# A change to a kernel

A Trainium2 kernel in raw Bass. Each change is traced through the code before it is run; then its result is given, and at the end why.

## The inputs

From the reference program:

~~~python
D_MODEL = 1024
BATCH = 1
SEQ = 128
DEPTH = 2
DEC_BATCH = 1
DEC_SEQ = 256
PAST_LEN = 128
GRID_W = 64
N_HEADS_NA = 8
HEAD_DIM_NA = 64
WIN_H = 8
WIN_W = 16
N_HEADS_MLA = 8
QK_NOPE_DIM = 64
QK_ROPE_DIM = 32
V_HEAD_DIM = 64
Q_LORA_RANK = 256
KV_LORA_RANK = 128
D_NA = N_HEADS_NA * HEAD_DIM_NA
D_MLA = N_HEADS_MLA * V_HEAD_DIM
D_MIX = D_NA + D_MLA
PROJ_SPLITS = (D_NA, 2 * D_NA, 3 * D_NA, 3 * D_NA + Q_LORA_RANK, 3 * D_NA + Q_LORA_RANK + KV_LORA_RANK)
D_IN_PROJ = 3 * D_NA + Q_LORA_RANK + KV_LORA_RANK + QK_ROPE_DIM
N_EXPERTS = 16
N_EXPERT_GROUPS = 4
EXPERTS_PER_GROUP = N_EXPERTS // N_EXPERT_GROUPS
GROUP_SCORE_K = 2
TOP_K = 2
D_EXPERT = 512
ROPE_THETA = 10000.0
RMS_EPS = 1e-6
Q_BLOCK = 128
NA_SCALE = HEAD_DIM_NA ** -0.5
MLA_SCALE = (QK_NOPE_DIM + QK_ROPE_DIM) ** -0.5
kernel_name = 'natten_mla_grouped_moe_prefix_dit'
~~~

The reference program's inputs, by name, type and shape:

~~~text
x_prompt: float32 [1, 128, 1024]
x_sample: float32 [1, 256, 1024]
cache_nat_k: float32 [1, 2, 128, 8, 64]
cache_nat_v: float32 [1, 2, 128, 8, 64]
cache_mla_ckv: float32 [1, 2, 128, 128]
cache_mla_krope: float32 [1, 2, 128, 32]
c: float32 [1, 1024]
c_ctx: float32 [1024]
norm1_g: float32 [2, 1024]
norm2_g: float32 [2, 1024]
w_ada: float32 [2, 1024, 6144]
b_ada: float32 [2, 6144]
w_in: float32 [2, 1024, 1952]
q_norm_g: float32 [2, 256]
w_uq: float32 [2, 256, 768]
kv_norm_g: float32 [2, 128]
w_ukv: float32 [2, 128, 1024]
rpb: float32 [2, 8, 15, 31]
w_out: float32 [2, 1024, 1024]
w_router: float32 [1024, 16]
b_router: float32 [16]
w_gate: float32 [2, 16, 1024, 512]
w_up: float32 [2, 16, 1024, 512]
w_down: float32 [2, 16, 512, 1024]
final_norm_g: float32 [1024]
~~~

## The kernel

This version passes the check below. Parts that the changes do not touch are left out, as marked.

~~~python
import numpy as np
import concourse.bass as bass
from concourse import mybir
from contextlib import ExitStack
P = 128
D = 1024
KD = D // P
CTX, LAT = 128, 256
TOK = CTX + LAT
NT = TOK // P
DEPTH = 2
HEADS, HD = 8, 64
ROPE = 32
QKD = HD + ROPE
RANK_Q, RANK_KV = 256, 128
D_NA = HEADS * HD
REST = RANK_Q + RANK_KV + ROPE
PAST = 128
GRID = 64
WIN_H, WIN_W = 8, 16
RPB_ROWS, RPB_COLS = 2 * WIN_H - 1, 2 * WIN_W - 1
E_ALL, GROUPS, E_GROUP = 16, 4, 4
F = 512
CAP, MAIN, TAIL = 96, 64, 32
SPARE = (2, 6)
FIXED = 3
BIG = 4
SORTED = E_ALL - FIXED
# ... lines 29 to 44 stand in the diff
NA_SCALE = HD ** -0.5
MLA_SCALE = QKD ** -0.5
SEGS = ((0, CTX, 0), (CTX, TOK, 1))
ADA_EARLY = 4
IT_REST, IT_V, IT_QK, IT_KOUT, IT_KC, IT_CQT, IT_CKVT, IT_KRT = 0, 3, 6, 14, 15, 16, 18, 19
IT_QM, IT_VM, IT_KM, IT_QMT, ITEMS = 20, 26, 30, 38, 46
UNITS = 24
OUT_DMAS = 4
COND_COLS = 32
MOD_AT = 128
LOGIT_AT = 384
ADA_PIECES = 12
ADA_ROUNDS = 3
POOL_LAT = (3, 6)
POOL_XN = (7,)
C_ID, C_TRI, C_ONE, C_MASK, C_COS, C_SIN, C_FOLD, C_SUM, C_SLOT, C_E, C_SUM_LAT, C_J, C_STEP, C_IOTA, C_TOKEN, C_PLACE, C_AT, C_TIE, C_RANK, C_N = (
    0, 128, 256, 384, 448, 512, 576, 584, 600, 616, 632, 648, 656, 681, 777, 783, 789, 803, 817, 831)
def is_spare(u):
    return u >= AHEAD
def slots_of(u):
    return CAP if is_spare(u) or u >= FIXED and RANK_AT.index(u) < BIG else MAIN
class Steps:
    def __init__(self, eng, sem):
        self.eng, self.sem, self.n = eng, sem, 0
# ... lines 69 to 73 left out
class Loads:
    def __init__(self):
        self.table, self.holder, self.landed = {}, {}, [0] * NSMALL
        self.spare, self.tenants = {}, {}
    def add(self, key, places, release):
# ... lines 79 to 81 left out
        self.landed[places[0]] += 32 if places[0] in SPLIT else 16
# ... lines 83 to 101 left out
def plan_loads():
    t = Loads()
    for l in range(DEPTH):
        first = (ADA_PIECES + 8 + 4 * UNITS_E) * l
# ... lines 106 to 116 left out
        for n, (kind, i, half) in enumerate(expert_order()):
            release = freed["d" if kind == "d" else "gu", i, half]
            t.add((kind, l, i, half), ROUND[n % len(ROUND):n % len(ROUND) + 1], release)
            t.tenants[l, ROUND[n % len(ROUND)]] = release
# ... lines 121 to 134 left out
def build(nc, a, outs, scratch, h_rows, y_rows):
    f32, i32 = mybir.dt.float32, mybir.dt.int32
    ALU, ACT, AX = mybir.AluOpType, mybir.ActivationFunctionType, mybir.AxisListType
    with ExitStack() as ctx:
        arena = ctx.enter_context(nc.sbuf_tensor("arena", [P, 53104], f32))
# ... lines 140 to 145 left out
        def tiles(ap, n):
            return ap.rearrange("p (a b) -> p a b", a=n)
        ring = take(BASE_SMALL * SMALL)
        loads = plan_loads()
        xT = tiles(take(KD * TOK), KD)
        hT_flat = take(KD * TOK)
        hT = tiles(hT_flat, KD)
        wide = take(KD * TOK)
        xn = tiles(wide, KD)
        tokx = tiles(wide, NT)
        qtok = tiles(wide[:, 0:NT * HEADS * QKD], NT)
        extra = take(4 * SMALL)
# ... lines 158 to 163 left out
        probT0 = wide[:, 0:1024].rearrange("p (u n) -> p u n", u=2)
# ... lines 165 to 168 left out
        cqT = tiles(probs_flat[:, 2016:2016 + 2 * TOK], 2)
        latent_in = take(8 * P)
        ckvT, krT = latent_in[:, 0:4 * P], latent_in[:, 4 * P:8 * P]
        small_rows = take(1024)
        ckvn = tiles(small_rows[:, 0:4 * P], 4)
        kr = tiles(small_rows[:, 4 * P:4 * P + 4 * QKD], 4)
        cond = small_rows[:, 992:1008].rearrange("p (k s) -> p k s", k=8)
        cond_e = small_rows[:, 1008:1024]
        latent_and_rows = take(HEADS * TOK + HEADS * 4 * P + 4 * D_NA + 512)
        latent_flat = latent_and_rows[:, 0:9216]
        ada_rows = latent_and_rows[:, 9216:9728]
        qmT = tiles(latent_flat[:, 0:HEADS * TOK], HEADS)
        kmT = tiles(latent_flat[:, 3072:3072 + HEADS * 4 * P], HEADS)
        vm = tiles(latent_flat[:, 7168:7168 + 4 * D_NA], 4)
        bias_flat = take(HEADS * 6 * GRID)
        bias = tiles(bias_flat, HEADS)
        k_out = take(D_NA)
        late_squares = tiles(latent_flat[:, 3072:6144], KD)
        hg = tiles(latent_flat[:, 3072:3072 + KD * CAP], KD)
        gated = [latent_flat[:, 3840 + 768 * i:4608 + 768 * i] for i in range(2)]
        silu = latent_flat[64:128, 5376:6144]
        th = latent_flat[0:64, 5376:6144]
# ... lines 191 to 197 stand in the diff
        second_hot = tiles(latent_flat[:, 5376:5664], NT)
# ... lines 199 to 206 stand in the diff
        y_hi, y_lo = end_hi, end_lo
        spot_hot = tiles(latent_flat[:, 3840:4416], 2 * NT)
        unit_val = latent_flat[:, 4416:4704].rearrange("p (j w u) -> p j w u", j=2 * NT, w=2)
        above = tiles(latent_flat[:, 4704:4854], 2 * NT)
        unit_hot = tiles(latent_flat[:, 4854:4998], 2 * NT)
        consts = take(C_N)
        ident = consts[:, C_ID:C_ID + P]
        tri = consts[:, C_TRI:C_TRI + P]
        ones = consts[:, C_ONE:C_ONE + P]
        mask = consts[:, C_MASK:C_MASK + GRID]
        cos = tiles(consts[:, C_COS:C_COS + 64], 2)
        sin = tiles(consts[:, C_SIN:C_SIN + 64], 2)
        e_idx = consts[:, C_E:C_E + E_ALL]
        rank_at = consts[:, C_AT:C_AT + SORTED]
        tie = consts[:, C_TIE:C_TIE + SORTED]
        rank_no = consts[:, C_RANK:C_RANK + SORTED]
        j_idx = consts[:, C_J:C_J + sum(SPARE)]
        steps = consts[:, C_STEP:C_STEP + UNITS_E + 1]
        iota = consts[:, C_IOTA:C_IOTA + CAP]
        token_no = consts[:, C_TOKEN:C_TOKEN + 2 * NT]
        place_no = consts[:, C_PLACE:C_PLACE + 2 * NT]
        fold = consts[:, C_FOLD:C_FOLD + 8].rearrange("p (g s) -> p g s", g=4)
# ... lines 229 to 234 left out
        kvg = tiles(take(2 * P), 2)
        rstd = take(P)
        mod = take(96).rearrange("p (c k s) -> p c k s", c=6, k=KD)
        gain = take(32).rearrange("p (n k s) -> p n k s", n=2, k=KD)
        eps = take(1)
        stat = take(6)
        rstat = vec[:, 2, 58:64]
        neg_max = take(4)
        sums = take(8)
        rsum = take(4)
        last_w = rstat[:, 0:NT]
        rope_t = ada_rows[:, 0:256]
        part_logits = ada_rows[:, 0:TOK]
        w_rg = ada_rows[:, 0:KD * COND_COLS].rearrange("p (k s e) -> p k s e", k=KD, s=2)
        rstd_sb = tiles(k_out[:, 0:TOK], NT)
        eps_wide = vec[:, 2, 64:65]
        warm = vec[:, 2, 65:66]
        pad = bias_flat[:, 0:RPB_ROWS * GRID]
        rt = tiles(take(10 * 48), 10)
        work = take(2 * sum(SPARE) * E_ALL)
        cmp = work[:, 0:4 * 48]
        rsum_rows = tiles(work[:, 0:2 * P], 2)
        group_hot = tiles(take(12), NT)
        shift_w, shift_row = rt[:, 8, 0:2 * E_ALL], rt[:, 9, :]
        cum = [take(E_ALL + 8) for _ in range(2)]
        spare_t = work
        slot_base, cap_e = take(E_ALL), take(E_ALL)
        sort = latent_flat[:, 5664:5664 + 3 * SORTED * SORTED + 4 * SORTED]
        last_two = latent_flat[:, 5286:5286 + 4 * NT].rearrange("p (j c) -> p j c", c=2)
        above_e, at_rank, spread_e = (sort[:, SORTED * SORTED * i:SORTED * SORTED * i + SORTED * SORTED].rearrange("p (e r) -> p e r", e=SORTED)
                                      for i in range(3))
        key, rank_e, order_f = (sort[:, 3 * SORTED * SORTED + SORTED * i:3 * SORTED * SORTED + SORTED * i + SORTED] for i in range(3))
        pick = vec[:, 2, 24:24 + 6 * NT]
        w_tok = vec[:, 2, 42:42 + 2 * NT]
        ctl_f = vec[:, 2, 48:50 + sum(SPARE)]
        ctl = ctx.enter_context(nc.sbuf_tensor("ctl", [P, 2 + sum(SPARE)], i32))
        order = ctx.enter_context(nc.sbuf_tensor("order", [P, SORTED], i32))
        row_i = ctx.enter_context(nc.sbuf_tensor("row_i", [P, 2 * UNITS_E], i32))
        psum = ctx.enter_context(nc.psum_tensor("psum", [P, 8, 512], f32))
        bank = [psum[:, b, :] for b in range(8)]
        def sem(name):
            return ctx.enter_context(nc.semaphore(name))
        consts_in, rows_in, x_in, router_in, pad_in = (sem(n) for n in ("consts_in", "rows_in", "x_in", "router_in", "pad_in"))
        cache_in = sem("cache_in")
        pad_zero, rpb_stored, bias_in, bias_ready, kr_zero = (sem(n) for n in (
            "pad_zero", "rpb_stored", "bias_in", "bias_ready", "kr_zero"))
        x_ps, x_evac = sem("x_ps"), sem("x_evac")
        vec_ps, vec_ready, cond_ready, eps_ready = sem("vec_ps"), sem("vec_ready"), sem("cond_ready"), sem("eps_ready")
        cond_exp = sem("cond_exp")
        cond_zero, ada_ps, ada_rows_ready, fold_ps = sem("cond_zero"), sem("ada_ps"), sem("ada_rows_ready"), sem("fold_ps")
        slot_full = [sem(f"slot_full{i}") for i in range(NSMALL)]
        slot_free = sem("slot_free")
# ... lines 287 to 302 left out
        h_stored, y_filled = sem("h_stored"), sem("y_filled")
        first_ps, first_copied = sem("first_ps"), sem("first_copied")
# ... lines 305 to 307 left out
        xg_in, y_out = [sem(f"xg_in{i}") for i in range(2)], [sem(f"y_out{i}") for i in range(2)]
        xg_spare, y_spare = [sem(f"xg_spare{l}") for l in range(DEPTH)], [sem(f"y_spare{l}") for l in range(DEPTH)]
        spare_in = [[sem(f"spare_in{l}_{c}") for c in range(2)] for l in range(DEPTH)]
        xt_ps, hg_act, hg_dve, gu_ps, tanh_ready, silu_ready, hid_ready = (sem(n) for n in (
            "xt_ps", "hg_act", "hg_dve", "gu_ps", "tanh_ready", "silu_ready", "hid_ready"))
# ... lines 313 to 315 left out
        act_step, dve_step = sem("act_step"), sem("dve_step")
# ... lines 317 to 324 left out
            if prev >= 0:
                eng.wait_ge(s, ITEMS // 2 * l + prev // 2 + 1)
        def item_wait(eng, l, j):
            eng.wait_ge(item_act if j % 2 == 0 else item_dve, ITEMS // 2 * l + j // 2 + 1)
        def slot(key):
            p = loads.at(key)[0]
            return ring[:, p * SMALL:p * SMALL + 2 * SMALL]
        def key_rows(key):
            return 2 if key[0] == "d" else 4
        def small(key):
            p = loads.at(key)[0]
            if p < BASE_SMALL:
                flat = ring[:, p * SMALL:p * SMALL + SMALL]
            elif p < BASE_SMALL + 4:
                flat = extra[:, (p - BASE_SMALL) * SMALL:(p - BASE_SMALL + 1) * SMALL]
            else:
                flat = {12: bias_flat, 13: wide, 16: latent_flat}[p][:, 0:SMALL]
            return tiles(flat, key_rows(key))
        def parts(key):
            p = loads.at(key)[0]
            if p not in SPLIT:
                return [small(key)]
# ... lines 347 to 353 stand in the diff
            return w[k % 4 // n][:, k % n, :]
        def down_row(w, c):
            return w[0][:, c % 2, :] if len(w) == 1 else w[c % 2][:, 0, :]
        def freed_before(l, u):
            return (ADA_PIECES + 8) * (l + 1) + 4 * (UNITS_E * l + u)
        def spread_at(n):
            return 4 if n else 0
        def sums_in(n):
            return bank[2] if n and n % 2 == 0 else bank[6]
        def ada_in(l, r):
            return bank[0] if l and r == 0 else bank[7]
        def mod_in(l, r):
            return bank[3] if l and r == 0 else bank[6]
        def squares(n):
            return late_squares if n % 2 else hT
        def normed(n):
            return hT if n % 2 else xn
        def thirds(x):
            return x.rearrange("p (g n) -> p g n", g=NT)
        def lat_on_pool(n, k):
            return n > 0 and n % 2 == 0 and k in POOL_LAT
        def lat_wait(eng, n, k):
            def done(pool):
                return sum(lat_on_pool(m, j) == pool for m in range(n + 1) for j in range(KD) if m < n or j <= k)
            pool = lat_on_pool(n, k)
            eng.wait_ge(h_lat_pool if pool else h_lat, done(pool))
        def xn_on_pool(n, k):
            return n % 2 == 1 and k in POOL_XN
        def xn_wait(eng, n, k):
            def done(pool):
                return sum(xn_on_pool(m, j) == pool for m in range(n + 1) for j in range(KD) if m < n or j <= k)
            pool = xn_on_pool(n, k)
            eng.wait_ge(xn_pool if pool else xn_ready, done(pool))
        def two_banks(b):
            return psum[:, b:b + 2, :].rearrange("p a n -> p (a n)")
        def unit_of(l, u):
            return UNITS_E * l + u
        def spares(o):
            first = AHEAD + sum(SPARE[0:o])
            return list(range(first, first + SPARE[o]))
        def rows_landed(eng, q):
            l, u = divmod(q, UNITS_E)
            if not is_spare(u):
                eng.wait_ge(xg_in[u % 2], 16 * ((E_ALL // 2 - 1 + u % 2) * l + u // 2 + u % 2))
            else:
                eng.wait_ge(xg_spare[l], 16 * (u - AHEAD + 1))
# ... lines 400 to 408 stand in the diff
        def y_of(q):
            l, u = divmod(q, UNITS_E)
            if l == DEPTH - 1 and u == LAST[0]:
# ... lines 412 to 420 stand in the diff
                two = key[0] != "d"
                return spare_in[key[1]][0 if two else 1], (64 if two else 32) * (key[2] - AHEAD + 1)
            return slot_full[p], full
        def pass_over(eng, owned):
            for s, at, share in owned:
                if at:
                    eng.wait_ge(s, at)
                eng.sem_inc(s, share)
        def overflow(eng, owned, body):
            used = eng.value_load(ctl[0:1, 0:1], min_val=0, max_val=1)
            with eng.If(used > 0):
                body(0)
                more = eng.value_load(ctl[0:1, 1:2], min_val=0, max_val=1)
                with eng.If(more > 0):
                    body(1)
                with eng.Else():
                    pass_over(eng, owned(1))
            with eng.Else():
                pass_over(eng, [(s, at, share * sum(SPARE) // SPARE[0]) for s, at, share in owned(0)])
        def overflow_last(eng, body, again):
            used = eng.value_load(ctl[0:1, 0:1], min_val=0, max_val=1)
            with eng.If(used > 0):
# ... lines 443 to 450 left out
        def _(sp):
            sp.dma_start(consts, a["consts"]).then_inc(consts_in, 16)
            sp.dma_start(tokx[:, 0, :], a["x_prompt"][0, :, :]).then_inc(x_in, 16)
            sp.dma_start(tokx[:, 1:3, :], a["x_sample"].rearrange("b (t p) d -> p (b t) d", p=P)).then_inc(x_in, 16)
            def load(key, dst, src):
                _, need, _ = loads.at(key)
                if need:
                    sp.wait_ge(slot_free, need)
                sp.dma_start(dst, src).then_inc(landed_at(key)[0], 16)
            def load_rows(key, src):
                _, need, _ = loads.at(key)
                if need:
                    sp.wait_ge(slot_free, need)
                dsts = parts(key)
                n = key_rows(key) // len(dsts)
                for i, dst in enumerate(dsts):
                    sp.dma_start(dst, src[:, n * i:n * i + n, :]).then_inc(landed_at(key)[0], 16)
            def cols(w, l, lo, hi):
                return w[l, :, lo:hi].rearrange("(k p) n -> p k n", p=P)
            def ada_weights(l, j):
                r, i = divmod(j, 4)
                src = a["w_ada"][l, 2 * P * i:2 * P * i + 2 * P, 2048 * r:2048 * r + 2048]
                load(("ada", l, j), tiles(slot(("ada", l, j)), 2), src.rearrange("(k p) n -> p k n", p=P))
            def expert_rows(w, l, e, half, n):
                src = w[l, bass.ds(e, 1), :, :].rearrange("a (p k) n -> p (a k) n", p=P)
                return src[:, n * half:n * half + n, :]
# ... lines 477 to 482 stand in the diff
                    load_rows(("d", l, u, half), expert_rows(a["w_down"], l, e, half, 2))
            for l in range(DEPTH):
                if l == 0:
                    for j in range(ADA_EARLY):
                        ada_weights(l, j)
                load(("rest", l), tiles(slot(("rest", l))[:, 0:KD * REST], KD), cols(a["w_in"], l, 3 * D_NA, 3 * D_NA + REST))
                load(("v", l), tiles(slot(("v", l)), KD), cols(a["w_in"], l, 2 * D_NA, 3 * D_NA))
                load(("q", l), tiles(slot(("q", l)), KD), cols(a["w_in"], l, 0, D_NA))
                load(("k", l), tiles(slot(("k", l)), KD), cols(a["w_in"], l, D_NA, 2 * D_NA))
                load(("uq", l), tiles(slot(("uq", l))[:, 0:2 * HEADS * QKD], 2), cols(a["w_uq"], l, 0, HEADS * QKD))
                load(("ukv", l), tiles(slot(("ukv", l))[:, 0:D], 1), cols(a["w_ukv"], l, 0, D))
                for j in range(ADA_EARLY, ADA_PIECES):
                    ada_weights(l, j)
                for i in range(2):
                    load(("out", l, i), tiles(slot(("out", l, i)), KD), cols(a["w_out"], l, 512 * i, 512 * i + 512))
                sp.wait_ge(o_ready, UNITS * (l + 1) + 1)
                sp.wait_ge(out_free, l + 2)
                gate_up_weights(l, 0, 0)
                gate_up_weights(l, 1, 1)
                down_weights(l, 0, 0)
                gate_up_weights(l, 2, 2)
                down_weights(l, 1, 1)
                down_weights(l, 2, 2)
                sp.wait_ge(htok_ps, 2 * NT * (l + 1))
                sp.wait_ge(ordered, l + 1)
                def ranked(u):
                    at = RANK_AT.index(u)
                    return sp.value_load(order[0:1, at:at + 1], min_val=0, max_val=E_ALL - 1)
                before = ranked(FIXED)
                gate_up_weights(l, FIXED, before)
                for u in range(FIXED + 1, AHEAD):
                    e = ranked(u)
                    gate_up_weights(l, u, e)
                    down_weights(l, u - 1, before)
                    before = e
                down_weights(l, AHEAD - 1, before)
                def spare_loads(o):
                    for u in spares(o):
                        k = sp.value_load(ctl[0:1, 2 + u - AHEAD:3 + u - AHEAD], min_val=0, max_val=E_ALL - 1)
                        gate_up_weights(l, u, k)
                        down_weights(l, u, k)
                    sp.wait_ge(slot_free, freed_before(l, spares(o)[-1] + 1))
                    sp.wait_ge(y_spare[l], 16 * sum(SPARE[0:o + 1]))
                if l == DEPTH - 1:
                    break
                sp.wait_ge(routed, l + 1)
                overflow(sp, lambda o: [], spare_loads)
                for i in range(2):
                    sp.wait_ge(y_out[i], 16 * (E_ALL - SUMMED) // 2 * (l + 1))
                sp.wait_ge(slot_free, max(loads.last(l, p) for p in END_PLACES) + 1)
                for t in range(NT):
                    sp.dma_start(y_hi[:, t, :], y_rows.ap()[P * t:P * t + P, :]).then_inc(y_hi_in[t], 16)
                    sp.dma_start(y_lo[:, t, :], y_rows.ap()[TOK + P * t:TOK + P * t + P, :]).then_inc(y_lo_in[t], 16)
# ... lines 536 to 538 left out
            def end_loads(again):
                for t in range(NT):
                    sp.dma_start(end_hi[:, t, :], y_rows.ap()[P * t:P * t + P, :]).then_inc(y_hi_in[t], 16)
                    sp.dma_start(end_lo[:, t, :], y_rows.ap()[TOK + P * t:TOK + P * t + P, :]).then_inc(y_lo_in[t], 16)
            def end_stores(again):
                for t in range(NT):
                    sp.wait_ge(y_ready, NT * again + t + 1)
                    dst = outs[0][0, :, :] if t == 0 else outs[1][0, P * (t - 1):P * t, :]
                    sp.dma_start(dst, end_lo[:, t, :]).then_inc(stored_y, 16)
            def spares_first(o):
                if o == 0:
                    sp.wait_ge(stored_y, 16 * NT)
                spare_loads(o)
            def end_again():
                end_loads(1)
                end_stores(1)
                sp.wait_ge(stored_y, 32 * NT)
            sp.wait_ge(slot_free, loads.last(DEPTH - 1, GAIN_ROW_PLACE) + 1)
            sp.dma_start(gain_row, a["final_norm_g"].partition_broadcast(P)).then_inc(gain_in, 16)
            for i in range(2):
                sp.wait_ge(y_out[i], 16 * (E_ALL - SUMMED) // 2 * DEPTH)
            sp.wait_ge(slot_free, max(loads.last(DEPTH - 1, p) for p in END_PLACES) + 1)
            end_loads(0)
            end_stores(0)
            sp.wait_ge(routed, DEPTH)
            overflow_last(sp, spares_first, end_again)
            sp.wait_ge(out_free, DEPTH + 1)
            sp.wait_ge(stored_y, 16 * NT)
        @block.gpsimd
        def _(pool):
# ... lines 569 to 628 left out
            biases(0)
            pool.wait_ge(x_evac, KD)
            for c in range(2):
                pool.dma_start(y_rows.ap()[TOK * c:TOK * c + TOK, :].rearrange("(p a) d -> p (a d)", p=P),
                               xT.rearrange("p k n -> p (k n)")).then_inc(y_filled, 16)
            for l in range(DEPTH):
                item_wait(pool, l, IT_KRT)
                pool.tensor_copy(kmT[HD:QKD, :, :], krT[HD:QKD, :].unsqueeze(1).to_broadcast([ROPE, HEADS, 4 * P])).then_inc(kr_spread, 1)
                item_wait(pool, l, IT_KOUT)
                pool.dma_start(outs[2][0, l, :, :, :].rearrange("p h d -> p (h d)"), k_out).then_inc(stored, 16)
                pool.dma_start(outs[3][0, l, :, :, :].rearrange("p h d -> p (h d)"), vtok[:, 0, :]).then_inc(stored, 16)
                pool.dma_start(outs[4][0, l, :, :], ckvn[:, 0, :]).then_inc(stored, 16)
                pool.dma_start(outs[5][0, l, :, :], kr[:, 0, HD:QKD]).then_inc(stored, 16)
                pool.wait_ge(stored, 16 * OUT_DMAS * l + 16 * OUT_DMAS)
                pool.sem_inc(out_free, 1)
                def gather(u):
                    q = unit_of(l, u)
                    landed = xg_in[u % 2]
                    if is_spare(u):
                        landed = xg_spare[l]
                        pool.wait_ge(xt_ps, q)
                        pool.wait_ge(gu_ps, q)
# ... lines 651 to 657 stand in the diff
                                            bass.IndirectOffsetOnAxis(ap=row_i[0:slots_of(u), u:u + 1], axis=0),
                                            bounds_check=TOK - 1, oob_is_err=False).then_inc(landed, 16)
                def scatter(u):
                    q = unit_of(l, u)
                    pool.wait_ge(y_act, q + 1)
                    pool.wait_ge(y_dve, q + 1)
                    taken = y_out[u % 2]
                    if is_spare(u):
                        taken = y_spare[l]
                        if u > AHEAD:
                            pool.wait_ge(taken, 16 * (u - AHEAD))
                    pool.indirect_dma_start(y_rows.ap(), bass.IndirectOffsetOnAxis(ap=row_i[0:slots_of(u), UNITS_E + u:UNITS_E + u + 1], axis=0),
                                            y_of(q)[0:slots_of(u), :], None,
                                            bounds_check=2 * TOK - 1, oob_is_err=False).then_inc(taken, 16)
                modulate(2 * l + 1)
                pool.wait_ge(y_filled, 32)
                pool.wait_ge(second_ready, l + 1)
                pool.wait_ge(h_stored, 16 * NT * (l + 1))
# ... lines 676 to 683 stand in the diff
                    units = spares(o)
                    for i in range(-2, len(units)):
                        if i + 2 < len(units):
                            gather(units[i + 2])
                        if i >= 0:
                            scatter(units[i])
                    pool.wait_ge(y_spare[l], 16 * sum(SPARE[0:o + 1]))
                def end_gates(again):
                    for t in range(NT):
                        pool.wait_ge(y_mixed, 2 * NT * l + NT * again + t + 1)
                        pool.wait_ge(row_ready, 4)
                        pool.tensor_tensor(end_hi[:, t, :], end_hi[:, t, :], gate_row[end_token(t)], ALU.mult).then_inc(mix_gated, 1)
                if l + 1 < DEPTH:
                    pool.wait_ge(routed, l + 1)
                    overflow(pool, lambda o: [], spare_rows)
                    modulate(2 * l + 2)
                    caches(l + 1)
                    biases(l + 1)
                else:
                    end_gates(0)
                    pool.wait_ge(routed, l + 1)
                    overflow_last(pool, spare_rows, lambda: end_gates(1))
        def copy_out(eng, l, parity, lo, hi, dst, width=512, parts=P, scale=None, start=lambda i: 0):
# ... lines 707 to 752 left out
        def _(pe):
# ... lines 754 to 817 left out
                    ins = nc.tensor.matmul(out[:, m, :, :], ada_rows[:, P * m:P * m + P], fold, start=True, stop=True)
                ins.then_inc(fold_ps, 1)
            def slots_T(q, frees=False):
                rows_landed(pe, q)
                if q:
                    pe.wait_ge(hg_act, q)
                    pe.wait_ge(hg_dve, q)
                n = slots_of(q % UNITS_E)
                x = x_of(q % UNITS_E)[0:n, :].rearrange("t (p k) -> t k p", k=KD)
                for k in range(KD):
                    ins = nc.tensor.transpose(bank[4 + k // 4][:, CAP * (k % 4):CAP * (k % 4) + n], x[:, k, :], ident[0:n, 0:n])
                    if frees and k == 0:
                        ins.then_inc(slot_free, 1)
                ins.then_inc(xt_ps, 1)
            def first_rows(l):
                n = slots_of(0)
                pe.wait_ge(first_hot_ready, l + 1)
                for t in range(NT):
                    pe.wait_ge(htok_ready, 2 * NT * l + 2 * t + 2)
                    for half in range(2):
                        ins = nc.tensor.matmul(bank[6 + half][0:n, :], first_hot[:, t, 0:n], htok[t][:, 512 * half:512 * half + 512],
                                               start=(t == 0), stop=(t == NT - 1))
# ... lines 840 to 846 stand in the diff
            def second_list(l):
                pe.wait_ge(second_hot_ready, l + 1)
                for t in range(NT):
                    ins = nc.tensor.matmul(bank[4][0:CAP, 0:1], second_hot[:, t, :], token_no[:, t:t + 1], start=(t == 0), stop=(t == NT - 1))
                ins.then_inc(second_ps, 1)
            def row_lists(l):
                pe.wait_ge(hots_ready, l + 1)
                for j in range(2 * NT):
                    ins = nc.tensor.matmul(bank[5][0:CAP, 160:160 + 2 * UNITS_E], spot_hot[:, j, :],
                                           unit_val[:, j, :, :].rearrange("p w u -> p (w u)"), start=(j == 0), stop=(j == 2 * NT - 1))
                ins.then_inc(rows_ps, 1)
            def last_rows(l):
                pe.wait_ge(last_hot_ready, l + 1)
                for t in range(NT):
                    ins = nc.tensor.transpose(bank[7][:, P * t:P * t + P], last_hot[:, t, :], ident)
                ins.then_inc(last_ps, 1)
            def gate_up(l, u, frees=False, between=None):
                q = unit_of(l, u)
                b = 2 * (q % 2)
                pe.wait_ge(hg_act, q + 1)
                pe.wait_ge(hg_dve, q + 1)
                if q >= 2:
# ... lines 869 to 902 left out
            def hidden_T(q, frees):
# ... lines 904 to 912 left out
                for c in range(2 if slots_of(q % UNITS_E) == CAP else 0):
# ... lines 914 to 941 left out
            def gate_rows():
                pe.wait_ge(diag_ready, 2)
                pe.wait_ge(hid_ready, unit_of(DEPTH - 1, LAST[0]) + 1)
                for n in range(4):
# ... lines 946 to 948 left out
                    nc.tensor.matmul(bank[(0, 1, 7, 0)[n]], ones, gate_row[s][:, 512 * half:512 * half + 512],
# ... lines 950 to 958 left out
            def end_products(again):
# ... lines 960 to 962 left out
                for t in range(NT):
# ... lines 964 to 969 left out
                    for half in range(2):
                        c = slice(512 * half, 512 * half + 512)
                        ins = nc.tensor.matmul(bank[b + half], last_sel[:, P * t:P * t + P], y_sb[s][:, c], start=False, stop=True)
                    ins.then_inc(acc_ps, 1)
            used = {}
            def experts(l, units, steady=True, ends=False):
# ... lines 976 to 982 left out
                for i, u in enumerate(units):
                    gate_up(l, u, frees=steady and i >= 2, between=x_early if ends and u == LAST[1] else None)
# ... lines 985 to 998 left out
                    if ends and u == LAST[0]:
                        gate_rows()
                if units[-1] == LAST[1] and l + 1 < DEPTH:
# ... lines 1002 to 1010 left out
            def combine(l):
                last = unit_of(l, LAST[1])
                pe.wait_ge(y_act, last + 1)
                pe.wait_ge(y_dve, last + 1)
                def pair(k):
                    nc.tensor.matmul(bank[SUM_BANK[k]][:, 0:TOK], y_sb[0][:, P * k:P * k + P], last_sel, start=True, stop=False)
# ... lines 1017 to 1043 left out
            def layer(l):
# ... lines 1045 to 1130 left out
                wkv = slot(("ukv", l))[:, 0:D].rearrange("p (h two d) -> p h two d", h=HEADS, two=2)
# ... lines 1132 to 1273 left out
                def owned(o):
                    q, n = unit_of(l, spares(o)[0]), SPARE[o]
                    return [(xt_ps, q, n), (gu_ps, q, n), (ht_ps, q, n), (down_ps, q, n), (slot_free, freed_before(l, spares(o)[0]), 4 * n)]
# ... lines 1277 to 1284 left out
                with pe.Else():
# ... lines 1286 to 1291 left out
                    pe.wait_ge(y_act, UNITS_E * (l + 1))
                    pe.wait_ge(y_dve, UNITS_E * (l + 1))
# ... lines 1294 to 1297 left out
        def _(act):
# ... lines 1299 to 1309 left out
            def norm(n):
# ... lines 1311 to 1314 left out
                    elif n:
                        act.wait_ge(scat_done, 8 * (n // 2 - 1) + k + 1)
                    nc.scalar.activation(squares(n)[:, k, :], xT[:, k, :], ACT.Square).then_inc(sq_ready, 1)
                act.wait_ge(ss_ps, n + 1)
                nc.scalar.activation(rstd[0:32 * NT, :], sums_in(n)[0:32 * NT, 256:256 + P], ACT.Sqrt, bias=eps_wide[0:32 * NT, :], scale=1024.0 / D).then_inc(std_ready, 1)
                if n and n % 2 == 0:
                    copy_rows(n // 2, 0)
                if n % 2:
                    act.wait_ge(part_ps, n // 2 + 1)
                    nc.scalar.activation(part_logits, bank[0][:, 0:TOK], ACT.Copy).then_inc(part_rows, 1)
                    load_table(ACT.Exp)
            def modulate(l, i):
                act.wait_ge(mod_ready, 2 * l + 1 + i)
                for k in range(KD):
                    if lat_on_pool(2 * l + i, k):
                        continue
                    xn_wait(act, 2 * l + i, k)
                    nc.scalar.activation(hT[:, k, CTX:TOK], normed(2 * l + i)[:, k, CTX:TOK], ACT.Identity, bias=mod[:, 3 * i, k, 1:2],
                                         scale=gain[:, i, k, 1:2]).then_inc(h_lat, 1)
            def copy_slots(q):
                if q % UNITS_E == 0:
                    l = q // UNITS_E
                    n = slots_of(0)
# ... lines 1338 to 1344 stand in the diff
                    for c, done in ((0, hg_act), (4, hg_dve)):
                        nc.scalar.activation(hg[:, c:c + 4, 0:n], bank[6 + c // 4][:, 0:4 * CAP].rearrange("p (k n) -> p k n", k=4)[:, :, 0:n],
                                             ACT.Copy).then_inc(done, 1)
                    return
                n = slots_of(q % UNITS_E)
                nc.scalar.activation(hg[:, 0:4, 0:n], bank[4][:, 0:4 * CAP].rearrange("p (k n) -> p k n", k=4)[:, :, 0:n],
                                     ACT.Copy).then_inc(hg_act, 1)
            def gate_tanh(q):
                b = 2 * (q % 2)
                act.wait_ge(gu_ps, q + 1)
                if q:
                    act.wait_ge(silu_ready, q)
                n = 8 * slots_of(q % UNITS_E)
                nc.scalar.activation(th[:, 0:n], two_banks(b)[0:64, 0:n], ACT.Tanh, scale=0.5).then_inc(tanh_ready, 1)
            def hidden_copy(q):
                act.wait_ge(ht_ps, q + 1)
                n = slots_of(q % UNITS_E)
                nc.scalar.activation(hidT[:, :, 0:n], bank[6][:, 0:4 * CAP].rearrange("p (c n) -> p c n", c=4)[:, :, 0:n],
                                     ACT.Copy).then_inc(hidT_ready, 1)
            def y_copy(q):
                act.wait_ge(down_ps, q + 1)
                y_taken(act, q)
                y = y_of(q)
                ins = nc.scalar.activation(y[0:MAIN, 0:512], bank[6][0:MAIN, :], ACT.Copy)
                for j in range(2 if slots_of(q % UNITS_E) == CAP else 0):
                    ins = nc.scalar.activation(y[MAIN:CAP, 256 * j:256 * j + 256], bank[7][TAIL * j:TAIL * j + TAIL, 0:256], ACT.Copy)
                ins.then_inc(y_act, 1)
            def experts(l, units, ends=False):
                copy_slots(unit_of(l, units[0]))
                for i, u in enumerate(units):
# ... lines 1375 to 1385 left out
                    if ends and u == LAST[0]:
                        for n in range(4):
                            s, half = divmod(n, 2)
                            act.wait_ge(row_ps, n + 1)
                            nc.scalar.activation(gate_row[s][:, 512 * half:512 * half + 512], bank[(0, 1, 7, 0)[n]], ACT.Copy).then_inc(row_ready, 1)
# ... lines 1391 to 1395 left out
            def end_scales(again):
# ... lines 1397 to 1401 left out
                for t in range(NT):
# ... lines 1403 to 1405 left out
                    nc.scalar.activation(stat[:, 3 + t:4 + t], stat[:, t:t + 1], ACT.Sqrt, bias=eps, scale=1.0 / D).then_inc(end_std, 1)
            st = Steps(act, act_step)
            for l in range(DEPTH):
# ... lines 1409 to 1459 left out
                for j in range(2 * NT):
                    act.wait_ge(htok_ps, 2 * NT * l + j + 1)
                    nc.scalar.activation(htok[j // 2][:, 512 * (j % 2):512 * (j % 2) + 512], bank[j % 4], ACT.Copy).then_inc(htok_ready, 1)
                    if j % 2:
                        act.wait_ge(htok_ready, 2 * NT * l + j + 1)
                        t = j // 2
                        act.dma_start(h_rows.ap()[P * t:P * t + P, :], htok[t]).then_inc(h_stored, 16)
# ... lines 1467 to 1489 left out
        def _(dve):
# ... lines 1491 to 1545 left out
            def router_weights(l):
# ... lines 1547 to 1549 left out
                prod = work[:, 0:KD * COND_COLS]
# ... lines 1551 to 1586 left out
            def route(l):
# ... lines 1588 to 1632 left out
                do(v.scalar_tensor_tensor(key, count[:, FIXED:E_ALL], float(E_ALL), tie, ALU.mult, ALU.add))
# ... lines 1634 to 1637 left out
                do(v.tensor_reduce(slot_base[:, FIXED:E_ALL], spread_e, AX.X, ALU.add))
                do(v.tensor_tensor(spread_e, at_rank, e_idx[:, FIXED:E_ALL].unsqueeze(2).to_broadcast(each_e), ALU.mult))
# ... lines 1640 to 1645 left out
                do(v.tensor_scalar(cap_e[:, FIXED:E_ALL], rank_e, BIG - 0.5, float(TAIL), ALU.is_lt, ALU.mult))
                do(v.tensor_scalar(cap_e[:, FIXED:E_ALL], cap_e[:, FIXED:E_ALL], float(MAIN), None, ALU.add))
# ... lines 1648 to 1674 left out
                do(v.tensor_tensor(above, wide_over(sel, UNITS_E + 1), steps.unsqueeze(1).to_broadcast([P, 2 * NT, UNITS_E + 1]), ALU.is_ge))
                do(v.tensor_reduce(spot, above, AX.X, ALU.add))
                do(v.tensor_tensor(unit_hot, above[:, :, 0:UNITS_E], above[:, :, 1:UNITS_E + 1], ALU.subtract))
                do(v.tensor_scalar(spot, spot, -float(CAP), float(CAP), ALU.mult, ALU.add))
                do(v.tensor_tensor(spot, spot, sel, ALU.add))
                do(v.tensor_tensor(unit_val[:, :, 0, :], unit_hot, wide_over(token_no, UNITS_E), ALU.mult))
                do(v.tensor_tensor(unit_val[:, :, 1, :], unit_hot, wide_over(place_no, UNITS_E), ALU.mult))
# ... lines 1682 to 1689 left out
                found = bank[5][0:CAP, 162:160 + 2 * UNITS_E]
                absent = spare_t[0:CAP, 2:2 * UNITS_E]
                do(v.tensor_scalar(absent, found, 0.5, 4096.0, ALU.is_lt, ALU.mult))
                v.scalar_tensor_tensor(row_i[0:CAP, 2:2 * UNITS_E], found, -1.0, absent, ALU.add, ALU.add).then_inc(rows_ready, 1)
                dve.wait_ge(rows_ready, l + 1)
                dve.wait_ge(h_stored, 16 * NT * (l + 1))
                do(v.tensor_tensor(last_two, unit_hot[:, :, LAST[0]:E_ALL], w_tok.unsqueeze(2).to_broadcast([P, 2 * NT, 2]), ALU.mult))
# ... lines 1697 to 1700 left out
                do(v.tensor_tensor(last_low, *weighted(NT, 0), ALU.mult))
                do(v.tensor_tensor(last_hot[:, :, 0:MAIN], *weighted(0, 0), ALU.mult))
                do(v.tensor_tensor(last_hot[:, :, 0:MAIN], last_hot[:, :, 0:MAIN], last_low, ALU.add))
                do(v.tensor_tensor(last_low, *weighted(NT, 1), ALU.mult))
                do(v.tensor_tensor(last_hot[:, :, MAIN:P], *weighted(0, 1), ALU.mult))
                v.tensor_tensor(last_hot[:, :, MAIN:P], last_hot[:, :, MAIN:P], last_low, ALU.add).then_inc(last_hot_ready, 1)
# ... lines 1707 to 1727 left out
            def copy_slots(q):
                if q % UNITS_E == 0:
                    return
                dve.wait_ge(xt_ps, q + 1)
                n = slots_of(q % UNITS_E)
                v.tensor_copy(hg[:, 4:8, 0:n], bank[5][:, 0:4 * CAP].rearrange("p (k n) -> p k n", k=4)[:, :, 0:n]).then_inc(hg_dve, 1)
            def gate(q):
# ... lines 1735 to 1738 left out
                n = 8 * slots_of(q % UNITS_E)
# ... lines 1740 to 1744 left out
            def y_copy(q):
# ... lines 1746 to 1749 left out
                for j in range(2, 4 if slots_of(q % UNITS_E) == CAP else 2):
                    ins = v.tensor_copy(y[MAIN:CAP, 256 * j:256 * j + 256], bank[7][TAIL * j:TAIL * j + TAIL, 0:256])
                ins.then_inc(y_dve, 1)
            def experts(l, units, ends=False):
                copy_slots(unit_of(l, units[0]))
                for i, u in enumerate(units):
# ... lines 1756 to 1758 left out
                    if ends and u == LAST[0]:
# ... lines 1760 to 1766 left out
            def gate_diagonals():
                dve.wait_ge(slot_free, loads.last(DEPTH - 1, GATE_ROW_PLACE) + 1)
                each = [P, KD, P]
                for s in range(2):
                    v.tensor_tensor(tiles(gate_row[s], KD), ident.unsqueeze(1).to_broadcast(each), mod[:, 5, :, s].unsqueeze(2).to_broadcast(each),
# ... lines 1772 to 1777 left out
            def gate_first(s):
                v.tensor_tensor(y_sb[s][0:MAIN, :], y_plain, gate_row[s][0:MAIN, :], ALU.mult)
            def gate_second(s):
                for j in range(2):
                    c, r = slice(512 * j, 512 * j + 512), slice(MAIN * j, MAIN * j + MAIN)
                    ins = v.tensor_tensor(y_sb[s][MAIN:P, c], bank[6][r, :], gate_row[s][r, c], ALU.mult)
                ins.then_inc(pair_gated, 1)
                return ins
            def end_norm(again):
                dve.wait_ge(gain_in, 16)
                for t in range(NT):
# ... lines 1789 to 1792 left out
                    v.scalar_tensor_tensor(end_lo[:, t, :], two_banks(END_BANK[t]), r, gain_row, ALU.mult, ALU.mult).then_inc(y_ready, 1)
            def ending():
                last = unit_of(DEPTH - 1, LAST[1])
# ... lines 1796 to 1799 left out
                for i in range(2):
                    dve.wait_ge(y_out[i], 16 * (E_ALL - SUMMED) // 2 * DEPTH)
# ... lines 1802 to 1963 left out
_OUTS = [(1, CTX, D), (1, LAT, D), (1, DEPTH, CTX, HEADS, HD), (1, DEPTH, CTX, HEADS, HD), (1, DEPTH, CTX, RANK_KV),
         (1, DEPTH, CTX, ROPE)]
def _constants():
# ... lines 1967 to 1975 left out
    half = ROPE // 2
# ... lines 1977 to 1989 left out
    c[:, C_STEP:C_STEP + UNITS_E + 1] = CAP * np.arange(UNITS_E + 1)
# ... lines 1991 to 2002 left out
def kernel(**inputs):
# ... lines 2004 to 2012 left out
    h_rows = nc.dram_tensor("token_rows", (TOK, D), f32, kind="Internal")
    y_rows = nc.dram_tensor("expert_rows", (2 * TOK, D), f32, kind="Internal")
# ... lines 2015 to 2017 left out
~~~

## The check

Each version is built for the chip and then run in the instruction-level simulator with its race detector on. The run must end, and the outputs must be finite and agree with the reference within bounds. A version can fail by a data race, a semaphore race, a deadlock, NaN or inf, wrong values, a read of memory that it has not written, or a refusal by the build. The simulator fills memory that was never written with NaN and refuses most reads of bytes that still belong to an earlier tile. The race detector takes semaphore waits and drains, with what follows from them, as order. Queue order serves between TensorE's matmuls and transposes, except in the row-tile case below; on another engine it does not order a compute instruction's write after an earlier compute instruction's read, whatever the distance. It also counts as data races, when nothing orders them, two engines on one PSUM bank and 32-partition quadrant, reads included; two matmuls from different row tiles of one tiling mode into one bank and quadrant; and two Pool instructions in which different Q7 cores both read or both write the same 16 partitions, the cores being counted from each operand's start partition. A wait on an engine's compute instruction covers its earlier compute instructions. Most reads of SBUF or PSUM bytes last written under another tensor's name are refused, padding included.

## Change 1, to the kernel above

~~~diff
--- before.py
+++ after.py
@@ -29,16 +29,16 @@
 UNITS_E = E_ALL + sum(SPARE)
 AHEAD = E_ALL
 END_PLACES = (8, 9, 10, 11)
-GATE_ROW_PLACE, GAIN_ROW_PLACE = 13, 14
+GATE_ROW_PLACE, GAIN_ROW_PLACE = 6, 7
 END_BANK = (0, 4, 2)
 SUM_BANK = (0, 1, 3, 4, 5, 6, 0, 1)
 SUMMED = 2
 LAST = (E_ALL - 2, E_ALL - 1)
 RANK_AT = (5, 7, 9, 11, 3, 4, 6, 8, 10, 12, 13) + LAST
 SMALL = 2048
-NSMALL = 19
-SPLIT = (14, 15, 17, 18)
-ROUND = (12, 0, 1, 2, 3, 8, 9, 10, 11, 13, 14, 15, 16, 17, 4, 5, 6, 7, 18)
+NSMALL = 20
+SPLIT = (14, 15, 17, 18, 19)
+ROUND = (12, 0, 1, 2, 3, 8, 9, 10, 11, 13, 14, 15, 4, 5, 16, 17, 6, 7, 18, 19)
 SPARE_GU, SPARE_D = ((6, 7), (8, 9)), (10, 11)
 BASE_SMALL = 8
 EPS = 1e-6
@@ -191,7 +191,7 @@
         hidT = tiles(latent_flat[:, 6144:6528], 4)
         y_sb = [latent_flat[:, 6528 + 1024 * i:7552 + 1024 * i] for i in range(2)]
         xg = [hT_flat[:, 1024 * i:1024 * i + 1024] for i in range(2)]
-        htok = [y_sb[0], y_sb[1], xg[0]]
+        htok = [y_sb[0], y_sb[1], xg[1]]
         y_spare_sb = ring[:, 4 * SMALL:4 * SMALL + 1024]
         x_spare = latent_in[:, 0:1024]
         first_hot = tiles(latent_flat[:, 4998:5286], NT)
@@ -199,8 +199,8 @@
         last_hot = tiles(latent_flat[:, 7552:7936], NT)
         last_low = tiles(latent_flat[:, 7936:8128], NT)
         last_sel = k_out[:, 0:TOK]
-        gate_row = [wide[:, D * s:D * s + D] for s in range(2)]
-        gain_row = wide[:, 2 * D:3 * D]
+        gate_row = [ring[:, 6 * SMALL + D * s:6 * SMALL + D * s + D] for s in range(2)]
+        gain_row = ring[:, 7 * SMALL:7 * SMALL + D]
         end_hi = tiles(extra[:, 0:NT * D], NT)
         end_lo = tiles(extra[:, 2 * SMALL:2 * SMALL + NT * D], NT)
         y_plain = xg[0][0:MAIN, :]
@@ -347,7 +347,8 @@
             halves = {14: (bias_flat[:, SMALL:SMALL + 1024], wide[:, SMALL:SMALL + 1024]),
                       15: (latent_in, caches_flat),
                       17: (latent_flat[:, SMALL:SMALL + 1024], small_rows),
-                      18: (hT_flat[:, SMALL:SMALL + 1024], latent_and_rows[:, 8704:9728])}[p]
+                      18: (hT_flat[:, SMALL:SMALL + 1024], latent_and_rows[:, 8704:9728]),
+                      19: (y_sb[1], xg[1])}[p]
             return [tiles(flat, key_rows(key) // 2) for flat in halves]
         def row(w, k):
             n = 4 // len(w)
@@ -400,9 +401,12 @@
         def y_taken(eng, q):
             l, u = divmod(q, UNITS_E)
             if not is_spare(u):
-                n = (E_ALL - SUMMED) // 2 * l + u // 2
+                before = (min(u, LAST[0]) - 1) % 2
+                n = (E_ALL - SUMMED) // 2 * l + (min(u, LAST[0]) + 1) // 2 if u else (E_ALL - SUMMED) // 2 * l
+                if before == 0:
+                    n = (E_ALL - SUMMED) // 2 * l + (u - 1) // 2 + 1
                 if n:
-                    eng.wait_ge(y_out[0 if u in LAST else u % 2], 16 * n)
+                    eng.wait_ge(y_out[before], 16 * n)
                 return
             if u > AHEAD:
                 eng.wait_ge(y_spare[l], 16 * (u - AHEAD))
@@ -412,9 +416,9 @@
                 return y_plain
             if u in LAST:
                 return y_sb[0][MAIN * (u - LAST[0]):MAIN * (u - LAST[0]) + MAIN, :]
-            return y_spare_sb if is_spare(u) else y_sb[u % 2]
+            return y_spare_sb if is_spare(u) else y_sb[0]
         def x_of(u):
-            return x_spare if is_spare(u) else xg[u % 2]
+            return x_spare if is_spare(u) else xg[0]
         def landed_at(key):
             p, _, full = loads.at(key)
             if key[0] in "gud" and len(key) == 4 and is_spare(key[2]):
@@ -477,6 +481,9 @@
             def gate_up_weights(l, u, e):
                 for half in range(2):
                     load_rows(("g", l, u, half), expert_rows(a["w_gate"], l, e, half, 4))
+                    if u == FIXED and half == 0:
+                        sp.wait_ge(h_stored, 16 * NT * (l + 1))
+                        sp.wait_ge(first_ps, 2 * (l + 1))
                     load_rows(("u", l, u, half), expert_rows(a["w_up"], l, e, half, 4))
             def down_weights(l, u, e):
                 for half in range(2):
@@ -651,7 +658,7 @@
                         if u > AHEAD:
                             pool.wait_ge(landed, 16 * (u - AHEAD))
                     elif u >= 2:
-                        pool.wait_ge(xt_ps, UNITS_E * l + u - 1)
+                        pool.wait_ge(xt_ps, UNITS_E * l + u)
                     elif l:
                         pool.wait_ge(xt_ps, UNITS_E * l)
                     pool.indirect_dma_start(x_of(u)[0:slots_of(u), :], None, h_rows.ap(),
@@ -676,8 +683,8 @@
                 gather(1)
                 pool.wait_ge(rows_ready, l + 1)
                 for i in range(-1, E_ALL - SUMMED + 1):
-                    if i + 3 < E_ALL:
-                        gather(i + 3)
+                    if 2 <= i + 2 < E_ALL:
+                        gather(i + 2)
                     if i >= 1:
                         scatter(i - 1)
                 def spare_rows(o):
@@ -840,7 +847,7 @@
                         if t == NT - 1:
                             ins.then_inc(first_ps, 1)
                 pe.wait_ge(first_copied, 2 * l + 2)
-                x = xg[0][0:n, :].rearrange("t (p k) -> t k p", k=KD)
+                x = y_sb[0][0:n, :].rearrange("t (p k) -> t k p", k=KD)
                 for k in range(KD):
                     ins = nc.tensor.transpose(bank[6 + k // 4][:, CAP * (k % 4):CAP * (k % 4) + n], x[:, k, :], ident[0:n, 0:n])
                 ins.then_inc(xt_ps, 1)
@@ -1338,7 +1345,7 @@
                     act.wait_ge(h_stored, 16 * NT * (l + 1))
                     for half in range(2):
                         act.wait_ge(first_ps, 2 * l + half + 1)
-                        nc.scalar.activation(xg[0][0:n, 512 * half:512 * half + 512], bank[6 + half][0:n, :],
+                        nc.scalar.activation(y_sb[0][0:n, 512 * half:512 * half + 512], bank[6 + half][0:n, :],
                                              ACT.Copy).then_inc(first_copied, 1)
                 act.wait_ge(xt_ps, q + 1)
                 if q % UNITS_E == 0:
~~~

### Trace

1. The diff, in order.
   - Constants: `GATE_ROW_PLACE, GAIN_ROW_PLACE` go from 13, 14 to 6, 7. `NSMALL` becomes 20, place 19 is split, and `ROUND` grows to 20 entries with 4, 5 ahead of 16, 17.
   - Views: `htok[2]` becomes `xg[1]`. `gate_row` and `gain_row` move into ring slots 6 and 7.
   - `parts`: place 19 is `(y_sb[1], xg[1])`.
   - `y_taken`, `y_of`, `x_of`: ordinary units share one `y_sb[0]` and one `xg[0]`.
   - Loads: for `u == FIXED`, half 0, SP gets waits on `h_stored` and `first_ps` before the `u` load.
   - Pool: `gather` waits one transpose later, and its loop runs one unit less ahead.
   - `first_rows` and `copy_slots(0)`: the unit 0 staging rows move from `xg[0]` to `y_sb[0]`.

2. `ROUND` by hand. The SP issue order is gu0 (n=0..3), gu1 (4..7), d0 (8,9), gu2 (10..13), d1 (14,15), d2 (16,17), then g3 half 0 (n=18) and u3 half 0 (n=19). So n=12,13 take places 4,5; n=14,15 take 16,17; n=16,17 take 6,7; n=18 takes 18; n=19 takes 19. The added waits stand just before the first use of place 19, and `enumerate` restarts in each layer, so this also holds for l=1.

3. Do those waits cover the old contents of place 19? It holds `htok[1]` and `htok[2]`. Readers are the ACT stores, covered by `h_stored` at 48(l+1), and the `first_rows` matmuls. `first_ps` gets two increments per layer, on the t=2 matmuls, and the wait is 2(l+1). As token rows, the bytes are free.

4. Does `y_taken` count correctly with one buffer?
   - u=1: `before`=0, n=7l+1, unit 0's scatter.
   - u=2: `before`=1, n=7l+3//2=7l+1, unit 1's scatter.
   - u=3: `before`=0, n=7l+2.
   - u=13: `before`=0, n=7l+7, unit 12's scatter.
   - u=14 and 15: `before`=1, n=7l+7, unit 13's scatter.
   - u=0: (0-1)%2=1, n=7l, all odd scatters of the previous layer, or nothing at l=0.
   Each value names the preceding scatter.

5. Gathers into `xg[0]`. `pool.wait_ge(xt_ps, UNITS_E * l + u)` for u=2 needs the transposes of units 0 and 1, so unit 1 has left `xg[0]`. The loop, i=-1..14, issues gathers 2..15 at i=0..13, and scatter i-1 follows: at i=1, gather(3) then scatter(0). Gather(3) needs unit 2's transposes, which need `hg` and gather(2), not scatter(0). No cycle appears in these lines. `rows_landed` keeps its parity counts: unit 2 waits for 16 on `xg_in[0]`, unit 1 for 16 on `xg_in[1]`.

6. Staging unit 0 in `y_sb[0]`, which is `htok[0]`. ACT waits for `h_stored`, then `first_ps` per half. PE runs t outside and half inside, so by the first increment both t=0 matmuls, the only readers of `htok[0]`, have issued earlier. MATMULs complete in program order on TensorE, as the Trainium skill's TensorE page says, so the overwrite follows those reads.

7. `htok[2]` now covers `hT_flat[1024:2048]`. Does its half 0 copy (1024:1536, in k=2,3) destroy inputs of a later transpose? The unprinted transpose body fixes the details; if half 1 reads k=4..7, its k=4 tokens 256..383 lie at 1792:1920, clear of half 0's write. The other copy waits for `htok_ps` 6l+6. Nothing fails here on the printed lines.

8. `y_plain` is `xg[0][0:MAIN, :]`, and unit 15 now also gathers into `xg[0]`. In the last layer unit 14's y is copied there after `down_ps`. Whether unit 15's transposes precede unit 14's down product lies in omitted PE lines. This remains open and carries no weight.

9. `gate_row` and `gain_row` in ring 6 and 7. They are written after `loads.last(DEPTH - 1, ...)` for those places. `SPARE_GU` names `(6, 7)` for spare weights, while `end_gates(1)` and the second `end_norm` read the rows after spare work. If the last layer overflows, those rows appear exposed. Whether the drawn inputs overflow is not visible.

10. What else lives in the new place 19? `y_sb[1]` is `latent_flat[:, 7552:8576]`. The unchanged lines `last_hot = tiles(latent_flat[:, 7552:7936], NT)` and `last_low = tiles(latent_flat[:, 7936:8128], NT)` lie entirely inside it. u3 half 0 writes its first part, 2 rows by 512 on 128 partitions, over all 1024 columns of `y_sb[1]`. So the weights and `last_hot` share 576 columns.

11. When is `last_hot` live? DVE does `dve.wait_ge(rows_ready, l + 1)` and `dve.wait_ge(h_stored, 16 * NT * (l + 1))`, then writes `last_low` and `last_hot`, ending with `.then_inc(last_hot_ready, 1)`. PE waits for that in `last_rows` and transposes `last_hot` into bank 7, ending with `last_ps`. The earlier first tenant of `y_sb[1]` after this was unit 1's y copy.

12. Does SP wait for any of it? Its waits before u3 half 0 are `htok_ps`, `ordered`, the slot's need, `h_stored` and `first_ps`. None names `last_hot_ready` or `last_ps`. DVE likewise waits for no landing in place 19. At l=0, `h_stored`=48 releases both sides. `first_ps`=2 comes from `first_rows`, which needs only `first_hot_ready` and the token rows.

13. Could `first_ps` or `ordered` carry the order indirectly? Only if PE called `last_rows` before `first_rows`, or DVE set `ordered` after the transposes of `last_hot`. The call order and the `ordered` increment are omitted. Yet `first_rows` stages unit 0 without row lists, `last_hot` needs `rows_ready` from the later list product, and SP needs `ordered` merely for the sorted expert numbers, computed well before `last_hot`. Could `slot_free` help? Place 19 has no earlier expert tenant in l=0, so no release of unit 0 is implied. The old 19-entry round put u3 half 0 in place 12, behind g0's release; that protection is gone.

14. Weighing. The DMA into `y_sb[1]` and the DVE writes, followed by PE reads, of `last_hot` have no visible ordering in either direction. A changed value could follow, but the detector should report the unordered accesses first. The spare-path overwrite is conditional, and `y_plain` is undecided. The forecast is a data race in layer 0, with the hidden call order as the remaining doubt.

Verdict before the run: it fails with a data race (chance of passing: 13 in 100).

### Result

The version failed with a data race.

~~~text
RaceCondition: Single-core race (core 0)
WRITE(arena) without proper synchronization with prior op WRITE(arena) that updates slot_full19 to 16, but this WRITE only waited on slot_full19 >= 0. The prior op is SDMA packets on HWDGE queue of SP (qSPDynamicHW) engines 0,1,2,3,4,5,6,7,8,9,10,11,12,13,14,15 (#46 on engine 0).
Prior Instruction I-145 :  SP DMACopy wait:S[first_ps]>=2 out=[dt.float32@arena_set+44416:[[53104, 128], [1, 1024]], R64[SP_bcreg0_lo:SP_bcreg0_hi]] in=[dt.float32@in_w_up_set:R[SP_tmp_135][[4096, 128], [1, 1024]], R64[SP_bcreg0_lo:SP_bcreg0_hi]] queue=qSPDynamicHW mode=Copy oob_is_err=True cce_op=AluOpType.bypass single_packet=False ant_dge_precooked=True  update:S[slot_full19]+=16
Current Instruction I-13879 : DVE TensorTensor wait:S[dve_step]>=124 out=[dt.float32@arena_set+44800:[[53104, 128], [1, 192]]] in=[dt.float32@arena_set+40992:[[53104, 128], [96, 3], [1, 64]], dt.float32@arena_set+42156:[[53104, 128], [2, 3], [0, 64]]] op=AluOpType.mult  update:S[dve_step]++1
~~~

## Trying a fix

Steps 10 to 12 found this. I-145 is the `w_up` DMA into `y_sb[1]` at 44416, released by `first_ps`>=2; I-13879 is DVE's `last_low` write at 44800, 384 columns in. SP needs `last_ps`, which also covers PE's reads of `last_hot`.

~~~diff
--- before.py
+++ after.py
@@ -485,4 +485,5 @@
                         sp.wait_ge(h_stored, 16 * NT * (l + 1))
                         sp.wait_ge(first_ps, 2 * (l + 1))
+                        sp.wait_ge(last_ps, l + 1)
                     load_rows(("u", l, u, half), expert_rows(a["w_up"], l, e, half, 4))
             def down_weights(l, u, e):
~~~

`last_rows` waits for `last_hot_ready` and adds one to `last_ps` per layer, so l+1 orders both DVE's writes and PE's reads before the DMA. A deadlock is unlikely: unit 1's y copy formerly reused these bytes, so `last_rows` likely precedes it, needing only weights issued earlier. The main remaining risks are `y_plain` against unit 15's gather and, upon overflow, `gate_row` in a spare weight slot. Chance of passing: 77 in 100.

The patched version passed the check.

The pass confirms that waiting for `last_ps` orders `last_low`, `last_hot` and PE's reads before the load; the patched version was not run on a chip. It cures the fault without moving a buffer. SP's later loads now wait for `last_rows` too. That `last_rows` runs once per layer and precedes unit 1's y copy was guessed from left-out lines. `gate_row` under overflow in the last layer stays unproven.

## Why change 1 failed

In the passing kernel no printed load place covered `latent_flat[:, 7552:8128]`, so the scratch met no weights there. The deciding rule comes from the message: a write over a DMA's bytes must be ordered with that DMA, here by holding the load until the scratch has been read.

A chip could be harmed too: with these bytes shared, a weight row that has landed can be overwritten before its use, or a late landing can destroy `last_hot` before PE reads it (not run).

The trace in hindsight. The forecast was right, by the reported cause; steps 10 to 12 decided it.

Step 6: "the only readers of `htok[0]`" is false. ACT's store to `h_rows` reads it too; the `h_stored` wait covers that.

Step 10: "the weights and `last_hot` share 576 columns" is loose: `last_hot` has 384 of them and `last_low` the other 192.

Step 12: "Its waits before u3 half 0 are" lists too few. SP also waited for `o_ready` and `out_free`; neither is `last_hot_ready` or `last_ps`. "`h_stored`=48 releases both sides" is loose: it meets one wait on each side, while SP still needs `first_ps` and DVE `rows_ready`.

Step 13: "that protection is gone" misleads. The wait for g0's release is gone, but place 12 is `bias_flat`; that release never guarded 7552:8128, which had no printed load.

The result closes step 13's doubt whether a hidden call order supplied the order. Steps 7, 8 and 13 leaned on left-out lines. The patched version leaves the lines of step 9's suspicion, the `gate_row` and `gain_row` places against spare weights, untouched, and the check passed; overflow in the last layer stays unseen.

To carry over. When a buffer's bytes become a new weight-load place, list every other view of those columns, short-lived scratch included, and find for each the wait, direct or through other waits, that orders its accesses against the load, and against the reads of the loaded weights where the view is written again.
